# A change to a kernel

A Trainium2 kernel in Tile for eight cores. Each change is traced through the code before it is run; then its result is given, and at the end why.

## The inputs

From the reference program:

~~~python
D_MODEL = 2048
BATCH = 1
SEQ = 256
DEPTH = 1
ATTN_WIDTH = D_MODEL // 2
ATTN_HEAD_DIM = 128
N_ATTN_HEADS = ATTN_WIDTH // ATTN_HEAD_DIM
SSM_WIDTH = D_MODEL - ATTN_WIDTH
SSM_HEAD_DIM = 64
N_SSM_HEADS = SSM_WIDTH // SSM_HEAD_DIM
N_SSM_GROUPS = 2
SSM_HEADS_PER_GROUP = N_SSM_HEADS // N_SSM_GROUPS
D_STATE = 128
SSM_CONV = 4
SSM_CHUNK = 256
SSM_CONV_CH = SSM_WIDTH + 2 * N_SSM_GROUPS * D_STATE
MOBA_BLOCK = 256
MOBA_TOPK = 3
MOBA_Q_CHUNK = 32
REL_BUCKETS = 32
REL_MAX_DIST = 128
FFN_DIM = 5632
FFN_CONV = 3
IN_COLS = 3 * ATTN_WIDTH + 2 * SSM_WIDTH + 2 * N_SSM_GROUPS * D_STATE + N_SSM_HEADS
EPS = 1e-6
kernel_name = 'hymba_moba_ssd_convffn_adaln'
_drawn_inputs = setup_float32
def setup_float32(seed: int = 0) -> dict:
    key = jax.random.key(0)
    ks = jax.random.split(key, 24)
    f32 = jnp.float32
    nrm = lambda k, shape, sc: jax.random.normal(k, shape, f32) * sc
    dt0 = jnp.exp(jax.random.uniform(ks[10], (DEPTH, N_SSM_HEADS), f32)
                  * (math.log(0.1) - math.log(0.001)) + math.log(0.001))
    return {
        'x': nrm(ks[0], (BATCH, SEQ, D_MODEL), 1.0),
        'c': nrm(ks[1], (BATCH, D_MODEL), 1.0),
        'w_ada': nrm(ks[2], (DEPTH, D_MODEL, 6 * D_MODEL), 0.5 * D_MODEL ** -0.5),
        'b_ada': nrm(ks[3], (DEPTH, 6 * D_MODEL), 0.01),
        'norm_mix_g': 1.0 + nrm(ks[4], (DEPTH, D_MODEL), 0.05),
        'w_in': nrm(ks[5], (DEPTH, D_MODEL, IN_COLS), D_MODEL ** -0.5),
        'rel_bias': nrm(ks[6], (REL_BUCKETS, N_ATTN_HEADS), 0.2),
        'attn_norm_g': 1.0 + nrm(ks[7], (DEPTH, ATTN_WIDTH), 0.05),
        'conv_ssm_w': nrm(ks[8], (DEPTH, SSM_CONV, SSM_CONV_CH), SSM_CONV ** -0.5),
        'conv_ssm_b': nrm(ks[9], (DEPTH, SSM_CONV_CH), 0.01),
        'dt_bias': dt0 + jnp.log(-jnp.expm1(-dt0)),
        'a_log': jnp.log(jax.random.uniform(ks[11], (DEPTH, N_SSM_HEADS), f32, 1.0, 16.0)),
        'd_skip': 1.0 + nrm(ks[12], (DEPTH, N_SSM_HEADS), 0.1),
        'ssm_norm_g': 1.0 + nrm(ks[13], (DEPTH, SSM_WIDTH), 0.05),
        'w_out': nrm(ks[14], (DEPTH, ATTN_WIDTH + SSM_WIDTH, D_MODEL), (ATTN_WIDTH + SSM_WIDTH) ** -0.5),
        'norm_ffn_g': 1.0 + nrm(ks[15], (DEPTH, D_MODEL), 0.05),
        'w_up': nrm(ks[16], (DEPTH, D_MODEL, 2 * FFN_DIM), D_MODEL ** -0.5),
        'conv_ffn_w': nrm(ks[17], (DEPTH, FFN_CONV, 2 * FFN_DIM), FFN_CONV ** -0.5),
        'conv_ffn_b': nrm(ks[18], (DEPTH, 2 * FFN_DIM), 0.01),
        'w_down': nrm(ks[19], (DEPTH, FFN_DIM, D_MODEL), FFN_DIM ** -0.5),
        'final_norm_g': 1.0 + nrm(ks[20], (D_MODEL,), 0.05),
    }
def setup_float32(seed=0):
    import zlib
    import numpy as np
    out = dict(_drawn_inputs(seed))
    spreads = {}
    factors = {'b_ada': 3.818,
     'norm_mix_g': 3.261,
     'rel_bias': 2.914,
     'attn_norm_g': 5.412,
     'conv_ssm_b': 21.467,
     'd_skip': 111.785,
     'ssm_norm_g': 4.974,
     'norm_ffn_g': 3.674,
     'conv_ffn_b': 8.0}
    for name, (base, spread) in spreads.items():
        noise = np.random.default_rng([zlib.crc32(name.encode()), seed]).standard_normal(out[name].shape)
        drawn = base * np.exp(spread * noise) if base else spread * noise
        out[name] = __import__('jax').numpy.asarray(drawn.astype(out[name].dtype))
    for name, factor in factors.items():
        out[name] = (out[name] * factor).astype(out[name].dtype)
    return out
def setup_inputs():
    return {k: jnp.asarray(v).astype(jnp.bfloat16) for k, v in setup_float32(0).items()}
~~~

## The kernel

This version passes the check below.

~~~python
import math
import ml_dtypes
import numpy as np
import concourse.bass as bass
from concourse import mybir
BF = mybir.dt.bfloat16
F32 = mybir.dt.float32
AF = mybir.ActivationFunctionType
OP = mybir.AluOpType
AX = mybir.AxisListType
ET = mybir.EngineType
NEG = -1.0e30
EPS = 1e-6
D = 2048
S = 256
KT = 16
FF = 5632
FS = 704
GROUPS = [list(range(8))]
def input_shard_spec():
    c8 = ("core_a", "core_b", "hbm")
    c4 = ("core_b", "hbm")
    return {
        "norm_mix_g": (None, c8),
        "rel_bias": (None, c4),
        "attn_norm_g": (None, c4),
        "ssm_norm_g": (None, c4),
        "dt_bias": (None, c4),
        "a_log": (None, c4),
        "d_skip": (None, c4),
        "w_out": (None, None, c8),
        "norm_ffn_g": (None, c8),
        "w_down": (None, None, c8),
        "final_norm_g": (c8,),
    }
def _const_tables():
    i = np.arange(128)
    ident = np.eye(128, dtype=np.float32)
    flip = np.ascontiguousarray(ident[::-1])
    ones = np.ones((128, 128), np.float32)
    upper = (i[:, None] <= i[None, :]).astype(np.float32)
    big = np.concatenate([ident, flip, upper, ones, upper], axis=1)
    hot = np.zeros((33, 384), np.float32)
    m = np.arange(383)
    dist = 255 - m
    n = np.maximum(dist, 0)
    nf = np.maximum(n, 16).astype(np.float32)
    large = 16 + (np.log(nf / np.float32(16)) / np.float32(math.log(128 / 16)) * np.float32(16)).astype(np.int32)
    large = np.minimum(large, 31)
    bucket = np.where(n < 16, n, large)
    for j in range(383):
        if dist[j] >= 0:
            hot[bucket[j], j] = 1.0
        else:
            hot[32, j] = NEG
    selm = np.zeros((8, 4 * 128), np.float32)
    selm[0:4, 0:128] = 1.0 / 1024
    selm[4:6, 128:256] = 1.0 / 512
    selm[6:8, 256:384] = 1.0 / 512
    selm[:, 384:512] = 1.0 / 2048
    b = ml_dtypes.bfloat16
    return big.astype(b), hot.astype(b), selm.astype(b)
def kernel(tc, ins, outs):
    nc = tc.nc
    big_np, hot_np, sel_np = _const_tables()
    big_d = nc.inline_tensor(big_np, name="k_big")
    hot_d = nc.inline_tensor(hot_np, name="k_hot")
    sel_d = nc.inline_tensor(sel_np, name="k_sel")
    u_d = nc.dram_tensor("u_scratch", [2, 384], BF)
    x, c = ins["x"], ins["c"]
    w_ada, w_in, w_up = ins["w_ada"], ins["w_in"], ins["w_up"]
    w_out, w_down = ins["w_out"], ins["w_down"]
    pid = nc.partition_id()
    sync_dep = mybir.DependencyInfo(mybir.DependencyClass.Sync, mybir.DependencyReason.DATA)
    with (
        tc.sbuf_pool(name="sb", bufs=1) as sb,
        tc.psum_pool(name="ps", bufs=6) as psp,
        tc.psum_pool(name="acc", bufs=1) as accp,
    ):
        cnt = [0]
        def T(shape, dt=BF, name=None, tag=None, **kw):
            cnt[0] += 1
            nm = name or f"t{cnt[0]}"
            return sb.tile(shape, dt, name=nm, tag=tag or nm, **kw)
        def PS(dt=F32, name=None):
            cnt[0] += 1
            return psp.tile([128, 512 if dt == F32 else 1024], dt, name=name or f"p{cnt[0]}", tag="bank")
        dn = [accp.tile([128, 512], F32, name=f"dn{i}") for i in range(2)]
        def busy(n):
            for _ in range(n):
                nc.tensor.matmul(dn[1][:, 0:512], ident, big[:, 0:512], start=True, stop=True)
        def spin(n):
            for _ in range(n):
                nc.tensor.matmul(dn[1][:, 0:1], ident, big[:, 0:1], start=True, stop=True)
        weights = []
        def wload(out, in_, eng=None, depth=4):
            i = (eng or nc.sync).dma_start(out=out, in_=in_)
            if depth and len(weights) >= depth:
                tc.add_manual_dep(i.ins, weights[-depth].ins.name, sync_dep, reason="pace")
            weights.append(i)
            return i
        c_sb = T([16, 128], name="c_sb")
        nc.scalar.dma_start(out=c_sb[:], in_=c[0, :].rearrange("(k p) -> k p", p=128))
        big = T([128, 640], name="big")
        nc.scalar.dma_start(out=big[:], in_=big_d[:, :])
        ident = big[:, 0:128]
        flip = big[:, 128:256]
        upper = big[:, 256:384]
        ones = big[:, 384:512]
        tri_full = big[:, 256:512]
        gmask = big[:, 256:640]
        ada_src = w_ada[0].rearrange("(k p) (n c) -> p k n c", p=128, c=D)
        ada = {}
        def load_ada(kind, depth, parts=range(4), after=None):
            if kind not in ada:
                ada[kind] = T([128, KT, 256], name=f"ada{kind}", tag="ada" if kind != 5 else "H", bufs=3 if kind != 5 else 2)
            t = ada[kind]
            for h in parts:
                i = wload(t[:, 4 * h : 4 * h + 4, :], ada_src[:, 4 * h : 4 * h + 4, kind, bass.ds(pid * 256, 256)], depth=depth)
                if after is not None and h == parts[0]:
                    tc.add_manual_dep(i.ins, after.ins.name, sync_dep, reason="leave the DMA queues to the exchange")
        x_sb = T([128, 2, D], name="x_sb", tag="x0")
        for i in range(2):
            nc.sync.dma_start(out=x_sb[:, i, :], in_=x[0, 128 * i : 128 * i + 128, :])
        load_ada(1, 0)
        rows1 = T([16, 128], name="rows1")
        nc.sync.dma_start(
            out=rows1[0:12, :],
            in_=ins["b_ada"][0].rearrange("(n c) -> n c", c=D)[:, bass.ds(pid * 256, 256)].rearrange("n (i p) -> n i p", p=128),
        )
        nc.sync.dma_start(out=rows1[12:14, :], in_=ins["norm_mix_g"][0].rearrange("(i p) -> i p", p=128))
        nc.sync.dma_start(out=rows1[14:16, :], in_=ins["norm_ffn_g"][0].rearrange("(i p) -> i p", p=128))
        load_ada(0, 0)
        a = pid // 4
        arm_index = {e: 1 - a for e in (ET.PE, ET.Activation, ET.DVE)}
        j4 = pid % 4
        g2 = j4 // 2
        w_in_t = w_in[0].rearrange("(k p) c -> p k c", p=128)
        win = T([128, KT, 768], name="win", tag="A")
        wdt = T([128, KT, 4], name="wdt")
        off = [
            pid * 256 + a * 2048,
            pid * 256 + a * 2048 + 1024,
            nc.s_assert_within((1 - a) * (j4 * 256) + a * (g2 * 128 + 3072) + 2048, 2048, 5248, skip_runtime_bounds_check_because="pid is in range(8)"),
            nc.s_assert_within((1 - a) * (j4 * 256) + a * (g2 * 128 + 3200) + 2176, 2176, 5504, skip_runtime_bounds_check_because="pid is in range(8)"),
        ]
        wid = [256, 256, 128, 128]
        pos = [0, 256, 512, 640]
        def load_win(s_, after=None, parts=range(4)):
            kk = KT // 4
            for h in parts:
                i = wload(
                    win[:, kk * h : kk * h + kk, pos[s_] : pos[s_] + wid[s_]],
                    w_in_t[:, kk * h : kk * h + kk, bass.ds(off[s_], wid[s_])],
                )
                if after is not None and h == parts[0]:
                    tc.add_manual_dep(i.ins, after.ins.name, sync_dep, reason="leave the DMA queues to the exchange")
        load_win(0, parts=range(2))
        hot = T([33, 384], name="hot")
        rel = T([33, 2], name="rel")
        nc.gpsimd.memset(rel[:], 1.0)
        nc.gpsimd.dma_start(out=hot[:], in_=hot_d[:, :])
        nc.gpsimd.dma_start(out=rel[0:32, :], in_=ins["rel_bias"][:, :])
        rows2 = T([24, 128], name="rows2")
        cw = ins["conv_ssm_w"][0]
        cb = ins["conv_ssm_b"]
        nc.gpsimd.dma_start(out=rows2[0:8, :], in_=cw[:, bass.ds(j4 * 256, 256)].rearrange("t (i p) -> t i p", p=128))
        nc.gpsimd.dma_start(out=rows2[8:12, :], in_=cw[:, bass.ds(g2 * 128 + 1024, 128)])
        nc.gpsimd.dma_start(out=rows2[12:16, :], in_=cw[:, bass.ds(g2 * 128 + 1280, 128)])
        nc.gpsimd.dma_start(out=rows2[16:18, :], in_=cb[0:1, bass.ds(j4 * 256, 256)].rearrange("o (i p) -> (o i) p", p=128))
        nc.gpsimd.dma_start(out=rows2[18:19, :], in_=cb[0:1, bass.ds(g2 * 128 + 1024, 128)])
        nc.gpsimd.dma_start(out=rows2[19:20, :], in_=cb[0:1, bass.ds(g2 * 128 + 1280, 128)])
        nc.gpsimd.dma_start(out=rows2[20:22, :], in_=ins["attn_norm_g"][0].rearrange("(i p) -> i p", p=128))
        nc.gpsimd.dma_start(out=rows2[22:24, :], in_=ins["ssm_norm_g"][0].rearrange("(i p) -> i p", p=128))
        xo = T([128, 2, 256], name="xo")
        nc.gpsimd.dma_start(out=xo[:], in_=x[0].rearrange("(i p) d -> p i d", p=128)[:, :, bass.ds(pid * 256, 256)])
        hv = T([128, 3, 4], name="hv")
        for i, nm in enumerate(("dt_bias", "a_log", "d_skip")):
            nc.gpsimd.dma_start(out=hv[:, i, :], in_=bass.AP(ins[nm], 0, [[0, 128], [1, 4]]))
        nc.gpsimd.dma_start(out=wdt[:], in_=w_in_t[:, :, bass.ds(j4 * 4 + 5632, 4)])
        def columns(rows, n, name, dt=F32):
            p = PS(BF)
            nc.tensor.transpose(p[:, 0:n], rows[0:n, :], ident[0:n, 0:n])
            t = T([128, n], dt, name=name)
            nc.vector.tensor_copy(t[:], p[:, 0:n])
            return t
        def mod_dots(kind):
            p = PS()
            for i in range(2):
                for k in range(KT):
                    nc.tensor.matmul(p[:, i : i + 1], ada[kind][:, k, 128 * i : 128 * i + 128], sc[:, k : k + 1], start=(k == 0), stop=(k == KT - 1))
            return p
        def mod_vec(kind):
            p = mod_dots(kind)
            t = T([128, 2], F32, name=f"mod{kind}")
            nc.vector.tensor_tensor(t[:], p[:, 0:2], v1[:, 2 * kind : 2 * kind + 2], op=OP.add)
            return t
        def gather(dst, src, pattern):
            with tc.collective(replica_groups=GROUPS, shared_outs=[dst], sems=1) as cc:
                (recv,) = cc.sems
                inc = cc.remote_dma_broadcast_einops(dst, src, remote_sem=recv, repeat=pattern)
                cc.wait_inc(recv, inc, acquire=[dst])
        mark_t = T([128, 1], F32, name="mark_t")
        def gathers(*triples, marked=None, waits=()):
            mark = None
            with tc.collective(replica_groups=GROUPS, shared_outs=[t[0] for t in triples], sems=len(triples)) as cc:
                incs = []
                waited = 0
                for n, (d, s_, p_) in enumerate(triples):
                    incs.append(cc.remote_dma_broadcast_einops(d, s_, remote_sem=cc.sems[n], repeat=p_, sizes={"q": 4} if "q" in p_ else None))
                    if n == marked:
                        mark = tc.keep_in_program_order(nc.gpsimd.memset(mark_t[:], 0.0))
                    ready = len(triples) if n == len(triples) - 1 else waits[n] if waits else 0
                    for m in range(waited, ready):
                        cc.wait_inc(cc.sems[m], incs[m], acquire=[triples[m][0]])
                    waited = max(waited, ready)
            return mark
        sc = T([128, 16], name="sc")
        ce = T([128, 16], F32, name="ce")
        gs = T([128, 2, 2], F32, name="gs")
        gsa = T([128, 8, 2, 2], F32, name="gsa")
        junk = T([128, D], name="junk", tag="wo")
        ss = T([128, 2], F32, name="ss")
        rs = T([128, 2], F32, name="rs")
        eps_t = T([128, 1], F32, name="eps_t")
        xT = T([128, KT, S], name="xT", tag="H", bufs=2)
        hT = T([128, KT, S], name="hT", tag="H", bufs=2)
        scr = T([128, 8 * 2 * 258], name="scr", tag="E2")
        dg = scr[:, 0:2048].rearrange("p (i c) -> p i c", i=16)
        u_sb = T([2, 384], name="u_sb")
        bias_r = T([128, 2, 256], name="bias_r")
        xoT = T([128, 2, S], name="xoT")
        pad = T([128, 4, 4 + S], name="pad")
        identf = T([128, 128], F32, name="identf")
        with tc.manual_schedule(engines={ET.PE, ET.Activation, ET.DVE, ET.Pool}):
            nc.vector.memset(eps_t[:], EPS)
            nc.gpsimd.memset(pad[:], 0.0)
            nc.gpsimd.tensor_copy(identf[:], ident)
            nc.scalar.preload_act_table_set("natural_log_exp_and_others")
            pc = PS(BF)
            nc.tensor.transpose(pc[:, 0:16], c_sb[:], ident[0:16, 0:16])
            nc.scalar.activation(ce[:], pc[:, 0:16], AF.Exp, scale=-1.0)
            nc.vector.tensor_scalar(ce[:], ce[:], 1.0, None, op0=OP.add)
            nc.vector.reciprocal(ce[:], ce[:])
            nc.vector.tensor_tensor(sc[:], ce[:], pc[:, 0:16], op=OP.mult)
            spin(48)
            busy(12)
            for i in range(2):
                nc.scalar.activation(junk[:], x_sb[:, i, :], AF.Square, accum_out=ss[:, i : i + 1])
                nc.scalar.activation(rs[:, i : i + 1], ss[:, i : i + 1], AF.Ln, bias=eps_t[:], scale=1.0 / D)
                nc.scalar.activation(rs[:, i : i + 1], rs[:, i : i + 1], AF.Exp, scale=-0.5)
                nc.vector.tensor_scalar(x_sb[:, i, :], x_sb[:, i, :], rs[:, i : i + 1], None, op0=OP.mult)
            v1 = columns(rows1, 16, "v1")
            m1 = mod_vec(1)
            nc.vector.scalar_tensor_tensor(gs[:, 0, :], m1[:], 1.0, v1[:, 12:14], op0=OP.add, op1=OP.mult)
            def turn_x(q):
                p = PS(BF)
                for kk in range(4):
                    for i in range(2):
                        k = 4 * q + kk
                        nc.tensor.transpose(p[:, 256 * kk + 128 * i : 256 * kk + 128 * i + 128], x_sb[:, i, 128 * k : 128 * k + 128], ident)
                dst = xT[:, 4 * q : 4 * q + 4, :].rearrange("p k t -> p (k t)")
                if q % 2:
                    nc.vector.tensor_copy(dst, p[:])
                else:
                    nc.scalar.copy(dst, p[:])
            def shift_dots(k0, k1):
                for k in range(k0, k1):
                    for i in range(2):
                        nc.tensor.matmul(p0[i][:, 0:1], ada[0][:, k, 128 * i : 128 * i + 128], sc[:, k : k + 1], start=(k == 0), stop=(k == KT - 1))
            turn_x(0)
            turn_x(1)
            p0 = [PS() for i in range(2)]
            turn_x(2)
            shift_dots(0, 8)
            turn_x(3)
            shift_dots(8, KT)
            for i in range(2):
                gs_done = nc.vector.tensor_tensor(gs[:, 1, i : i + 1], p0[i][:, 0:1], v1[:, i : i + 1], op=OP.add)
            load_win(0, gs_done, parts=(2, 3))
            load_win(2)
            load_win(3)
            load_win(1)
            v2 = columns(rows2, 24, "v2")
            pu = PS()
            nc.tensor.matmul(pu[0:2, 0:384], rel[:], hot[:], start=True, stop=True)
            nc.vector.tensor_copy(u_sb[:], pu[0:2, 0:384])
            gather(gsa[:], gs[:], "R p a b -> S p R a b")
            nc.gpsimd.dma_start(out=u_d[:, :], in_=u_sb[:])
            pxo = PS(BF)
            for dt_ in range(2):
                for i in range(2):
                    nc.tensor.transpose(pxo[:, 256 * dt_ + 128 * i : 256 * dt_ + 128 * i + 128], xo[:, i, 128 * dt_ : 128 * dt_ + 128], ident)
            nc.vector.tensor_copy(xoT[:].rearrange("p a t -> p (a t)"), pxo[:, 0:512])
            busy(5)
            for k in range(KT):
                s1 = gsa[:, k // 2, 0, k % 2 : k % 2 + 1]
                s2 = gsa[:, k // 2, 1, k % 2 : k % 2 + 1]
                if k % 3 == 2:
                    nc.scalar.activation(hT[:, k, :], xT[:, k, :], AF.Identity, bias=s2, scale=s1)
                else:
                    nc.vector.tensor_scalar(hT[:, k, :], xT[:, k, :], s1, s2, op0=OP.mult, op1=OP.add)
            for i in range(8):
                nc.gpsimd.tensor_scalar(dg[:, i, :], ident, v2[:, i : i + 1], None, op0=OP.mult)
            nc.gpsimd.dma_start(out=bias_r[:], in_=bass.AP(u_d, 0, [[1, 128], [384, 2], [1, 256]]))
            for i in range(8, 16):
                nc.gpsimd.tensor_scalar(dg[:, i, :], ident, v2[:, i : i + 1], None, op0=OP.mult)
            sel = T([8, 512], name="sel")
            nc.gpsimd.dma_start(out=sel[:], in_=sel_d[:, :])
            rows3 = T([44, 128], name="rows3")
            fw = ins["conv_ffn_w"][0].rearrange("t (g c) -> t g c", c=FF)
            fb = ins["conv_ffn_b"].rearrange("t (g c) -> t g c", c=FF)
            for g in range(2):
                nc.gpsimd.dma_start(out=rows3[15 * g : 15 * g + 15, :], in_=fw[:, g, bass.ds(pid * FS, 640)].rearrange("t (i p) -> t i p", p=128))
                nc.gpsimd.dma_start(out=rows3[33 + 5 * g : 38 + 5 * g, :], in_=fb[0, g : g + 1, bass.ds(pid * FS, 640)].rearrange("o (i p) -> (o i) p", p=128))
            nc.gpsimd.dma_start(out=rows3[30:33, :].rearrange("t (g c) -> t g c", g=2), in_=fw[:, :, bass.ds(pid * FS + 640, 64)])
            nc.gpsimd.dma_start(out=rows3[43:44, :].rearrange("t (g c) -> t g c", g=2), in_=fb[:, :, bass.ds(pid * FS + 640, 64)])
            fin_g = T([128, 256], name="fin_g")
            nc.gpsimd.dma_start(out=fin_g[:], in_=bass.AP(ins["final_norm_g"], 0, [[0, 128], [1, 256]]))
        load_ada(2, 4)
        load_ada(4, 4)
        load_ada(3, 4)
        wo = T([128, KT, 256], name="wo", tag="wo")
        def load_out(h, after=None):
            i = wload(wo[:, 4 * h : 4 * h + 4, :], w_out[0].rearrange("(k p) c -> p k c", p=128)[:, 4 * h : 4 * h + 4, :])
            if after is not None:
                tc.add_manual_dep(i.ins, after.ins.name, sync_dep, reason="leave the DMA queues to the exchange")
        load_out(0)
        load_out(1)
        load_out(2)
        load_out(3)
        load_ada(5, 4, range(2))
        wu = T([128, KT, 2, FS], name="wu")
        wu_src = w_up[0].rearrange("(k p) (g c) -> p k g c", p=128, c=FF)
        def load_up(c0, c1, after=None, first=0, parts=range(8)):
            for g in range(2):
                for kq in range(4):
                    if 4 * g + kq not in parts:
                        continue
                    i = wload(wu[:, 4 * kq : 4 * kq + 4, g, c0:c1], wu_src[:, 4 * kq : 4 * kq + 4, g, bass.ds(pid * FS + c0, c1 - c0)])
                    if after is not None and 4 * g + kq == first:
                        tc.add_manual_dep(i.ins, after.ins.name, sync_dep, reason="leave the DMA queues to the exchange")
        pay1 = [T([128, S], name=f"pay1_{h}") for h in range(2)]
        st1 = T([1, 2, S], name="st1")
        def proj(p, c0, w=128, o0=0):
            for k in range(KT):
                nc.tensor.matmul(p[:, o0 : o0 + S], win[:, k, c0 : c0 + w], hT[:, k, :], start=(k == 0), stop=(k == KT - 1))
        def hilo(dst, p):
            nc.scalar.copy(dst[:, 0, :], p)
            return nc.vector.tensor_tensor(dst[:, 1, :], p, dst[:, 0, :], op=OP.subtract)
        mods = {k: T([128, 2], F32, name=f"mod{k}") for k in (2, 3, 4, 5)}
        def mod_add(kind, p):
            nc.vector.tensor_tensor(mods[kind][:], p[:, 0:2], v1[:, 2 * kind : 2 * kind + 2], op=OP.add)
        def attn_arm():
            qk = T([128, 4, S], name="qk")
            v_sb = T([128, 2, 256], name="v_sb")
            sq = T([128, 2, S], name="sqa")
            mx = T([128, 4], F32, name="mx")
            sm = T([128, 4], F32, name="sm")
            prs = [T([128, 384], name=f"pr{h}") for h in range(2)]
            pTs = [T([128, 384], name=f"pT{h}") for h in range(2)]
            spans = ((0, 256), (256, 384))
            def qk_proj(m):
                p = PS()
                proj(p, 128 * m)
                if m < 2:
                    nc.scalar.activation(qk[:, m, :], p[:, 0:S], AF.Identity, scale=128.0**-0.5)
                else:
                    nc.vector.tensor_copy(qk[:, m, :], p[:, 0:S])
            def logits(h):
                ps_ = PS()
                nc.tensor.matmul(ps_[:, 0:256], flip, bias_r[:, h, :], start=True, stop=False)
                nc.tensor.matmul(ps_[:, 0:256], qk[:, h, 128:256], qk[:, 2 + h, :], start=False, stop=True)
                nc.tensor.matmul(ps_[:, 256:384], flip, bias_r[:, h, 128:256], start=True, stop=False)
                nc.tensor.matmul(ps_[:, 256:384], qk[:, h, 0:128], qk[:, 2 + h, 0:128], start=False, stop=True)
                for i, (lo, hi) in enumerate(spans):
                    n = 2 * h + i
                    nc.vector.tensor_reduce(mx[:, n : n + 1], ps_[:, lo:hi], axis=AX.X, op=OP.max, negate=True)
                    nc.scalar.activation(prs[h][:, lo:hi], ps_[:, lo:hi], AF.Exp, bias=mx[:, n : n + 1], accum_out=sm[:, n : n + 1])
            def norm(h):
                nc.vector.reciprocal(sm[:, 2 * h : 2 * h + 2], sm[:, 2 * h : 2 * h + 2])
                for i, (lo, hi) in enumerate(spans):
                    nc.vector.tensor_scalar(prs[h][:, lo:hi], prs[h][:, lo:hi], sm[:, 2 * h + i : 2 * h + i + 1], None, op0=OP.mult)
            def vproj(i):
                p = PS()
                for k in range(KT):
                    nc.tensor.matmul(p[:, 0:256], hT[:, k, 128 * i : 128 * i + 128], win[:, k, 512:768], start=(k == 0), stop=(k == KT - 1))
                nc.scalar.copy(v_sb[:, i, :], p[:, 0:256])
            def turn(h):
                pt = PS(BF)
                nc.tensor.transpose(pt[:, 0:128], prs[h][:, 256:384], ident)
                nc.tensor.transpose(pt[:, 128:256], prs[h][:, 0:128], ident)
                nc.tensor.transpose(pt[:, 256:384], prs[h][:, 128:256], ident)
                nc.vector.tensor_copy(pTs[h][:], pt[:, 0:384])
            def pv(h):
                po = PS()
                nc.tensor.matmul(po[:, 0:256], v_sb[:, 0, 128 * h : 128 * h + 128], pTs[h][:, 0:256], start=True, stop=False)
                nc.tensor.matmul(po[:, 128:256], v_sb[:, 1, 128 * h : 128 * h + 128], pTs[h][:, 256:384], start=False, stop=True)
                nc.scalar.activation(sq[:, h, :], po[:, 0:256], AF.Square)
                nc.vector.tensor_scalar(pay1[h][:], po[:, 0:256], v2[:, 20 + h : 21 + h], None, op0=OP.mult)
                nc.tensor.matmul(pstat[0:1, 0:256], ones[:, 0:1], sq[:, h, :], start=(h == 0), stop=(h == 1))
            qk_proj(0)
            qk_proj(1)
            vproj(0)
            vproj(1)
            qk_proj(2)
            logits(0)
            qk_proj(3)
            logits(1)
            norm(0)
            norm(1)
            mod_add(2, mod_dots(2))
            mod_add(4, mod_dots(4))
            pstat = PS()
            turn(0)
            turn(1)
            pv(0)
            pv(1)
            hilo(st1, pstat[0:1, 0:256])
            mod_add(3, mod_dots(3))
            busy(14)
            for _ in range(6):
                nc.vector.memset(sm[:, 0:1], 0.0)
        def ssm_arm():
            dsk = T([128, 2], F32, name="dsk")
            ea = T([128, 4], F32, name="ea")
            nc.scalar.activation(ea[:], hv[:, 1, :], AF.Exp)
            vd = T([128, 2, 4], F32, name="vd")
            va = T([128, 2, 4], F32, name="va")
            dtv = T([128, 2, 4], F32, name="dtv")
            adt = T([128, 2, 4], F32, name="adt")
            ah = T([128, 2, 4], name="ah")
            al = T([128, 2, 4], name="al")
            xbc = T([128, 4, S], name="xbc")
            def conv_in(m, c0):
                p = PS()
                proj(p, c0)
                nc.vector.tensor_copy(pad[:, m, 4 : 4 + S], p[:, 0:S])
            def conv(m):
                p2 = PS()
                for t in range(4):
                    nc.tensor.matmul(p2[:, 0:S], dg[:, (2 * t + m if m < 2 else 4 * m + t), :], pad[:, m, 1 + t : 1 + t + S], start=(t == 0), stop=(t == 3))
                nc.scalar.activation(xbc[:, m, :], p2[:, 0:S], AF.Silu, bias=v2[:, 16 + m : 17 + m])
            conv_in(0, 0)
            pd4 = PS()
            for k in range(KT):
                nc.tensor.matmul(pd4[0:4, 0:S], wdt[:, k, :], hT[:, k, :], start=(k == 0), stop=(k == KT - 1))
            d4 = T([4, S], F32, name="d4")
            nc.scalar.copy(d4[:], pd4[0:4, 0:S])
            conv_in(1, 128)
            pd = PS()
            for i in range(2):
                nc.tensor.transpose(pd[:, 4 * i : 4 * i + 4], d4[:, 128 * i : 128 * i + 128], identf[0:4, 0:4])
            for i in range(2):
                nc.vector.tensor_tensor(vd[:, i, :], pd[:, 4 * i : 4 * i + 4], hv[:, 0, :], op=OP.add)
            nc.scalar.activation(va[:], vd[:], AF.Abs)
            nc.scalar.activation(va[:], va[:], AF.Exp, scale=-1.0)
            nc.scalar.activation(va[:], va[:], AF.Ln, bias=1.0)
            for h in range(4):
                nc.vector.tensor_copy(dsk[64 * (h % 2) : 64 * (h % 2) + 64, h // 2 : h // 2 + 1], hv[64 * (h % 2) : 64 * (h % 2) + 64, 2, h : h + 1])
            nc.vector.scalar_tensor_tensor(dtv[:], vd[:], 0.0, va[:], op0=OP.max, op1=OP.add)
            for i in range(2):
                nc.vector.scalar_tensor_tensor(adt[:, i, :], dtv[:, i, :], -1.0, ea[:], op0=OP.mult, op1=OP.mult)
            nc.vector.tensor_copy(ah[:], adt[:])
            nc.vector.tensor_tensor(al[:], adt[:], ah[:], op=OP.subtract)
            ab = scr[:, 2048:4096].rearrange("p (q i h c) -> p q i h c", q=2, i=2, h=4)
            for q_, srcq in enumerate((ah, al)):
                for i in range(2):
                    nc.vector.tensor_copy(ab[:, q_, i], srcq[:, i, :].unsqueeze(2).to_broadcast([128, 4, 128]))
            conv_in(2, 512)
            pa = PS()
            for q_, srcq in enumerate((ah, al)):
                nc.tensor.matmul(pa[:, 0:4], upper, srcq[:, 0, :], start=(q_ == 0), stop=(q_ == 1))
            for q_, srcq in enumerate((ah, al)):
                nc.tensor.matmul(pa[:, 4:8], ones, srcq[:, 0, :], start=(q_ == 0), stop=False)
                nc.tensor.matmul(pa[:, 4:8], upper, srcq[:, 1, :], start=False, stop=(q_ == 1))
            acs = T([128, 8], F32, name="acs")
            nc.vector.tensor_copy(acs[:], pa[:, 0:8])
            Lt = []
            for h in range(4):
                pe_ = PS()
                for q_ in range(2):
                    nc.tensor.matmul(pe_[:, 0:256], ab[:, q_, 0, h, :], tri_full, start=(q_ == 0), stop=False)
                    nc.tensor.matmul(pe_[:, 128:256], ab[:, q_, 1, h, :], upper, start=False, stop=(q_ == 1))
                e = T([128, 384], F32, name=f"le{h}", tag="le", bufs=2)
                nc.vector.tensor_scalar(e[:, 0:256], pe_[:, 0:256], acs[:, h : h + 1], 0.0, op0=OP.subtract, op1=OP.min)
                nc.vector.tensor_scalar(e[:, 256:384], pe_[:, 128:256], acs[:, 4 + h : 5 + h], 0.0, op0=OP.subtract, op1=OP.min)
                L = T([128, 384], name=f"L{h}")
                nc.scalar.activation(L[:], e[:], AF.Exp)
                Lt.append(L)
            conv(0)
            conv(1)
            conv_in(3, 640)
            conv(2)
            zs = T([128, 2, S], name="zs")
            X = T([128, 2, 4, 64], name="X")
            sq = T([128, 2, S], name="sqs")
            ys = [T([128, S], F32, name=f"y{m}") for m in range(2)]
            pstat = PS()
            def zproj(m):
                p = PS()
                proj(p, 256 + 128 * m)
                nc.scalar.activation(zs[:, m, :], p[:, 0:S], AF.Silu)
            def tokens(m):
                px = PS(BF)
                for i in range(2):
                    nc.tensor.transpose(px[:, 128 * i : 128 * i + 128], xbc[:, m, 128 * i : 128 * i + 128], ident)
                nc.vector.tensor_tensor(
                    X[:, :, 2 * m : 2 * m + 2, :], px[:, 0:256].rearrange("p (i h d) -> p i h d", i=2, h=2),
                    dtv[:, :, 2 * m : 2 * m + 2].unsqueeze(3).to_broadcast([128, 2, 2, 64]), op=OP.mult,
                )
            def mix(m):
                py = PS()
                for hh in range(2):
                    h = 2 * m + hh
                    o = py[64 * hh : 64 * hh + 64, :]
                    nc.tensor.matmul(o[:, 0:256], X[:, 0, h, :], Lt[h][:, 0:256], start=True, stop=False)
                    nc.tensor.matmul(o[:, 128:256], X[:, 1, h, :], Lt[h][:, 256:384], start=False, stop=True)
                nc.vector.scalar_tensor_tensor(ys[m][:], xbc[:, m, :], dsk[:, m : m + 1], py[:, 0:256], op0=OP.mult, op1=OP.add)
            def finish(m):
                nc.vector.tensor_tensor(ys[m][:], ys[m][:], zs[:, m, :], op=OP.mult)
                nc.scalar.activation(sq[:, m, :], ys[m][:], AF.Square)
                nc.vector.tensor_scalar(pay1[m][:], ys[m][:], v2[:, 22 + m : 23 + m], None, op0=OP.mult)
            def stat(m):
                nc.tensor.matmul(pstat[0:1, 0:256], ones[:, 0:1], sq[:, m, :], start=(m == 0), stop=(m == 1))
            zproj(0)
            conv(3)
            tokens(0)
            tokens(1)
            pg = PS()
            nc.tensor.matmul(pg[:, 0:256], xbc[:, 2, 0:128], xbc[:, 3, :], start=True, stop=True)
            nc.tensor.matmul(pg[:, 256:384], xbc[:, 2, 128:256], xbc[:, 3, 128:256], start=True, stop=True)
            G = T([128, 384], name="G")
            nc.vector.tensor_tensor(G[:], pg[:, 0:384], gmask, op=OP.mult)
            for h in range(4):
                nc.vector.tensor_tensor(Lt[h][:], Lt[h][:], G[:], op=OP.mult)
            zproj(1)
            mix(0)
            finish(0)
            mix(1)
            finish(1)
            p2_ = mod_dots(2)
            p4_ = mod_dots(4)
            p3_ = mod_dots(3)
            stat(0)
            stat(1)
            hilo(st1, pstat[0:1, 0:256])
            mod_add(2, p2_)
            mod_add(4, p4_)
            mod_add(3, p3_)
            busy(14)
            nc.scalar.preload_act_table_set("natural_log_exp_and_others")
        with tc.manual_schedule(engines={ET.PE, ET.Activation, ET.DVE}):
            for arm in tc.Switch(arm_index, 2):
                if arm == 1:
                    attn_arm()
                else:
                    ssm_arm()
        ev1 = [T([128, 8, S], name=f"ev1_{h}", tag=f"x{h}") for h in range(2)]
        sv1 = T([8, 2, S], name="sv1")
        sent = gathers(
            (ev1[0][:], pay1[0][:], "R p t -> S p R t"),
            (ev1[1][:], pay1[1][:], "R p t -> S p R t"),
            (sv1[:], st1[:], "R p a t -> S (R p) a t"),
            marked=2,
        )
        mid = tc.manual_schedule(engines={ET.PE, ET.Activation, ET.DVE})
        mid.__enter__()
        gate_m, scale_f, shift_f = mods[2], mods[4], mods[3]
        gsf = T([128, 2], F32, name="gsf")
        nc.vector.scalar_tensor_tensor(gsf[:], scale_f[:], 1.0, v1[:, 14:16], op0=OP.add, op1=OP.mult)
        load_ada(5, 4, range(2, 4), sent)
        load_up(0, 256, parts=range(7))
        xog = T([128, 2, S], F32, name="xog")
        for i in range(2):
            nc.vector.tensor_scalar(xog[:, i, :], xoT[:, i, :], gsf[:, i : i + 1], None, op0=OP.mult)
        def sum_stat(p, n, sv):
            for q_ in range(2):
                nc.tensor.matmul(p, sel[:, 128 * n : 128 * n + 128], sv[:, q_, :], start=(q_ == 0), stop=(q_ == 1))
        def rstd(dst, p):
            nc.scalar.activation(dst, p, AF.Ln, bias=eps_t[:])
            nc.scalar.activation(dst, dst, AF.Exp, scale=-0.5)
        x1 = T([128, 2, S], F32, name="x1")
        pay2 = [T([128, 258], name=f"pay2_{i}") for i in range(2)]
        st2 = T([1, 2, S], name="st2")
        sq2 = T([128, 2, S], name="sq2", tag="sqa")
        for i in range(2):
            nc.vector.tensor_copy(pay2[i][:, 256:258], shift_f[:, i : i + 1].to_broadcast([128, 2]))
        lnv = T([128, 2, S], F32, name="lnv")
        ln0 = T([128, S], F32, name="ln0", tag="v_sb")
        ratio = T([128, 2, S], name="ratio", tag="X")
        R0 = T([128, S], F32, name="R0", tag="bias_r")
        pp = [PS() for i in range(2)]
        def out_mm(r0, r1, i, first, last):
            ks = [(r, h) for h in range(2) for r in range(r0, r1)]
            for q_, (r, h) in enumerate(ks):
                nc.tensor.matmul(
                    pp[i][:, 0:S], wo[:, 2 * r + h, 128 * i : 128 * i + 128], ev1[h][:, r, :],
                    start=(first and q_ == 0), stop=(last and q_ == len(ks) - 1),
                )
        pr0 = PS()
        sum_stat(pr0[:, 0:256], 0, sv1)
        pr1 = PS()
        for g in range(2):
            sum_stat(pr1[:, 256 * g : 256 * g + 256], 1 + g, sv1)
        nc.scalar.activation(ln0[:], pr0[:, 0:256], AF.Ln, bias=eps_t[:])
        for g in range(2):
            nc.scalar.activation(lnv[:, g, :], pr1[:, 256 * g : 256 * g + 256], AF.Ln, bias=eps_t[:])
            nc.vector.tensor_tensor(lnv[:, g, :], lnv[:, g, :], ln0[:], op=OP.subtract)
        for g in range(2):
            nc.scalar.activation(ratio[:, g, :], lnv[:, g, :], AF.Exp, scale=-0.5)
        nc.scalar.activation(R0[:], ln0[:], AF.Exp, scale=-0.5)
        for i in range(2):
            out_mm(0, 4, i, True, False)
        for g in range(2):
            for h in range(2):
                pair = ev1[h][:, 4 + 2 * g : 6 + 2 * g, :]
                nc.vector.tensor_tensor(pair, pair, ratio[:, g : g + 1, :].to_broadcast([128, 2, S]), op=OP.mult)
            for i in range(2):
                out_mm(4 + 2 * g, 6 + 2 * g, i, False, g == 1)
        tm = T([128, 2, S], F32, name="tm", tag="qk")
        for i in range(2):
            x1_near = nc.vector.scalar_tensor_tensor(tm[:, i, :], pp[i][:, 0:S], gate_m[:, i : i + 1], R0[:], op0=OP.mult, op1=OP.mult)
            nc.vector.scalar_tensor_tensor(pay2[i][:, 0:S], tm[:, i, :], gsf[:, i : i + 1], xog[:, i, :], op0=OP.mult, op1=OP.add)
        for i in range(2):
            nc.vector.tensor_tensor(x1[:, i, :], tm[:, i, :], xoT[:, i, :], op=OP.add)
            nc.scalar.activation(sq2[:, i, :], x1[:, i, :], AF.Square)
        v3 = columns(rows3, 44, "v3")
        def tap(t, idx):
            j = 15 * (idx // 5) + 5 * t + idx % 5 if idx < 10 else 30 + t
            return v3[:, j : j + 1]
        wsum = T([128, 11], F32, name="wsum")
        for g0, st_ in ((0, 0), (5, 15)):
            nc.vector.tensor_tensor(wsum[:, g0 : g0 + 5], v3[:, st_ : st_ + 5], v3[:, st_ + 5 : st_ + 10], op=OP.add)
            nc.vector.tensor_tensor(wsum[:, g0 : g0 + 5], wsum[:, g0 : g0 + 5], v3[:, st_ + 10 : st_ + 15], op=OP.add)
        nc.vector.tensor_tensor(wsum[:, 10:11], v3[:, 30:31], v3[:, 31:32], op=OP.add)
        nc.vector.tensor_tensor(wsum[:, 10:11], wsum[:, 10:11], v3[:, 32:33], op=OP.add)
        p5_ = mod_dots(5)
        busy(6)
        pst2 = PS()
        for i in range(2):
            nc.tensor.matmul(pst2[0:1, 0:S], ones[:, 0:1], sq2[:, i, :], start=(i == 0), stop=(i == 1))
        hilo(st2, pst2[0:1, 0:S])
        x1t = T([128, 2, 256], F32, name="x1t", tag="xbc")
        def turn_x1():
            for tt in range(2):
                px1 = PS()
                for i in range(2):
                    nc.tensor.transpose(px1[:, 128 * i : 128 * i + 128], x1[:, i, 128 * tt : 128 * tt + 128], identf[:])
                nc.scalar.copy(x1t[:, tt, :], px1[:, 0:256])
        gfb = T([128, 256], F32, name="gfb", tag="zs")
        gds = [T([128, 128], name=f"gd{g}") for g in range(2)]
        mod_add(5, p5_)
        for g in range(2):
            nc.vector.tensor_scalar(gds[g][:], ident, mods[5][:, g : g + 1], None, op0=OP.mult)
        ev2 = [T([128, 8, 258], name=f"ev2_{i}", tag=f"E{2 + i}") for i in range(2)]
        sv2 = T([8, 2, S], name="sv2")
        sent = gathers(
            (ev2[0][:], pay2[0][:], "R p t -> S p R t"),
            (ev2[1][:], pay2[1][:], "R p t -> S p R t"),
            (sv2[:], st2[:], "R p a t -> S (R p) a t"),
            marked=1,
            waits=(0, 2),
        )
        mid.__exit__(None, None, None)
        load_up(0, 256, sent, 7, parts=(7,))
        load_up(256, 704)
        wd = T([128, 8, 6, 256], name="wd", tag="A")
        wd_src = w_down[0].rearrange("(r f) c -> f r c", r=8)
        for i in range(5):
            for rh in range(2):
                wload(wd[:, 4 * rh : 4 * rh + 4, i, :], wd_src[128 * i : 128 * i + 128, 4 * rh : 4 * rh + 4, :])
        for r in range(8):
            wload(wd[16 * r : 16 * r + 16, 0:4, 5, :], w_down[0, FS * r + 640 : FS * r + 704, :].rearrange("(q p) c -> p q c", q=4))
        Rf = T([128, S], F32, name="Rf")
        wm = T([128, KT, 2, 64], name="wm")
        def up_tile(idx):
            p = PS()
            for q_ in range(KT):
                h, r = q_ // 8, q_ % 8
                k = 2 * r + h
                if idx == 0 and q_ == 8:
                    turn_x1()
                if idx < 5:
                    lhs = wu[:, k, 0, 128 * idx : 128 * idx + 128]
                elif idx < 10:
                    lhs = wu[:, k, 1, 128 * (idx - 5) : 128 * (idx - 5) + 128]
                else:
                    lhs = wm[:, k, :, :].rearrange("p g c -> p (g c)")
                nc.tensor.matmul(p[:, 0:257], lhs, ev2[h][:, r, 0:257], start=(q_ == 0), stop=(q_ == KT - 1))
            return p
        def conv_tile(n, idx, p):
            u = T([128, 4 + S], name=f"u{n}", tag="u", bufs=4)
            nc.vector.tensor_scalar(u[:, 2:4], p[:, 256:257].to_broadcast([128, 2]), -1.0, None, op0=OP.mult)
            bia = T([128, 1], F32, name=f"bia{n}", tag="bia", bufs=4)
            nc.vector.scalar_tensor_tensor(bia[:], p[:, 256:257], wsum[:, idx : idx + 1], v3[:, 33 + idx : 34 + idx], op0=OP.mult, op1=OP.add)
            nc.vector.tensor_tensor(u[:, 4 : 4 + S], p[:, 0:S], Rf[:], op=OP.mult)
            o = T([128, S], name=f"cv{n}", tag="cv", bufs=4)
            if n < 10:
                nc.scalar.activation(o[:], u[:, 4 : 4 + S], AF.Identity, bias=bia[:], scale=tap(2, idx))
            else:
                nc.vector.tensor_scalar(o[:], u[:, 4 : 4 + S], tap(2, idx), bia[:], op0=OP.mult, op1=OP.add)
            nc.vector.scalar_tensor_tensor(o[:], u[:, 3 : 3 + S], tap(1, idx), o[:], op0=OP.mult, op1=OP.add)
            nc.vector.scalar_tensor_tensor(o[:], u[:, 2 : 2 + S], tap(0, idx), o[:], op0=OP.mult, op1=OP.add)
            return o
        evs = {}
        block = []
        n_up = 0
        for j_, i in enumerate(range(6)):
            at = T([128, S], name=f"at{i}", tag=f"L{i}" if i < 4 else None)
            sg = T([128, S], name=f"sg{i}", tag="sg", bufs=2)
            if j_ % 2 == 0:
                evp = T([128, 2, 8, S], name=f"ev3_{j_}", tag="H" if j_ < 4 else "ev3", bufs=2 if j_ < 4 else 1)
            ev = evp[:, j_ % 2]
            if i < 5:
                pg_ = up_tile(i) if i not in (1, 3) else pg_next
                if i == 2:
                    pg_next = up_tile(3)
                pv_ = up_tile(5 + i)
                if i == 0:
                    pg_next = up_tile(1)
                    prf = PS()
                    sum_stat(prf[:, 0:256], 3, sv2)
                    rstd(Rf[:], prf[:, 0:256])
                    tc.keep_in_program_order(nc.scalar.preload_act_table(AF.Silu))
                og = conv_tile(n_up, i, pg_)
                ov = conv_tile(n_up + 1, 5 + i, pv_)
                if i == 1:
                    for g in range(2):
                        tc.keep_in_program_order(nc.scalar.copy(wm[:, :, g, :], wu[:, :, g, 640:704]))
                n_up += 2
                nc.scalar.activation(sg[:], og[:], AF.Silu)
                nc.vector.tensor_tensor(at[:], sg[:], ov[:], op=OP.mult)
            else:
                om = conv_tile(n_up, 10, up_tile(10))
                n_up += 1
                vv = T([64, S], name="vlow")
                nc.vector.tensor_copy(vv[:], om[64:128, :])
                nc.scalar.activation(sg[0:64, :], om[0:64, :], AF.Silu)
                nc.vector.tensor_tensor(at[0:64, :], sg[0:64, :], vv[:], op=OP.mult)
            evs[i] = ev
            if i < 5:
                block.append((ev, at[:], "R p t -> S p R t"))
            else:
                block.append((ev[:, 0:4, :], at[0:64, :], "R (q p) t -> S (R p) q t"))
        with tc.manual_schedule(engines={ET.Pool}):
            gathers(*block, waits=(0, 0, 0, 3, 3))
        tc.keep_in_program_order(nc.scalar.preload_act_table_set("natural_log_exp_and_others"))
        order = (0, 1, 2, 3, 4, 5)
        def down(tt, tiles):
            for i in tiles:
                ev = evs[i]
                n_ = 8 if i < 5 else 4
                for r in range(n_):
                    nc.tensor.matmul(
                        dn[tt][:, 0:256], ev[:, r, 128 * tt : 128 * tt + 128], wd[:, r, i, :],
                        start=(i == 0 and r == 0), stop=(i == order[-1] and r == n_ - 1),
                    )
        with tc.manual_schedule(engines={ET.PE, ET.DVE}):
            down(0, order[:3])
            pgf = PS()
            for g in range(2):
                nc.tensor.matmul(pgf[:, 128 * g : 128 * g + 128], ones, gds[g][:], start=True, stop=True)
            nc.vector.tensor_copy(gfb[:], pgf[:, 0:256])
            down(1, order[:2])
            down(0, order[3:])
            down(1, order[2:])
        ot = T([128, 2, 8, 256], name="ot", tag="wo")
        pay4, ev4, st4, stat4, sf = [], [], [], [], []
        for tt in range(2):
            pay4.append(T([128, 256], name=f"pay4_{tt}"))
            ev4.append(T([128, 8, 256], name=f"ev4_{tt}", tag=f"x{tt}"))
            st4.append(T([128, 8], F32, name=f"st4_{tt}"))
            stat4.append(T([128, 1], F32, name=f"stat4_{tt}"))
            sf.append(T([128, 1], F32, name=f"sf{tt}"))
        def residual(tt):
            jk = T([128, 256], name=f"jk{tt}")
            x2 = T([128, 256], F32, name=f"x2_{tt}", tag=f"y{tt}")
            nc.vector.tensor_tensor(x2[:], dn[tt][:, 0:256], gfb[:], op=OP.mult)
            nc.vector.tensor_tensor(x2[:], x2[:], x1t[:, tt, :], op=OP.add)
            nc.vector.tensor_tensor(pay4[tt][:], x2[:], fin_g[:], op=OP.mult)
            nc.scalar.activation(jk[:], x2[:], AF.Square, accum_out=stat4[tt][:])
        def exchange(tt, spans):
            gathers(
                (st4[tt][:], stat4[tt][:], "R p a -> S p (R a)"),
                *[(ev4[tt][lo:hi], pay4[tt][lo:hi, :], "R p t -> S p R t") for lo, hi in spans],
            )
        def last_rstd(tt):
            nc.vector.tensor_reduce(sf[tt][:], st4[tt][:], axis=AX.X, op=OP.add)
            nc.scalar.activation(sf[tt][:], sf[tt][:], AF.Ln, bias=eps_t[:], scale=1.0 / D)
            nc.scalar.activation(sf[tt][:], sf[tt][:], AF.Exp, scale=-0.5)
        def scale_dve(tt, lo, hi):
            nc.vector.tensor_scalar(ot[lo:hi, tt, 0:6, :], ev4[tt][lo:hi, 0:6, :], sf[tt][lo:hi], None, op0=OP.mult)
        def scale_act(tt, lo, hi):
            nc.scalar.activation(ot[lo:hi, tt, 6:8, :], ev4[tt][lo:hi, 6:8, :], AF.Identity, scale=sf[tt][lo:hi])
        def store(tt, lo, hi):
            nc.sync.dma_start(out=outs[0][0, 128 * tt + lo : 128 * tt + hi, :], in_=ot[lo:hi, tt].rearrange("p r d -> p (r d)"))
        halves = ((0, 64), (64, 128))
        with tc.manual_schedule(engines={ET.DVE, ET.Activation}):
            residual(0)
            exchange(0, ((0, 128),))
            last_rstd(0)
            scale_act(0, 0, 128)
            residual(1)
            scale_dve(0, 0, 128)
            exchange(1, halves)
            store(0, 0, 128)
            last_rstd(1)
            for lo, hi in halves:
                scale_dve(1, lo, hi)
                scale_act(1, lo, hi)
                store(1, lo, hi)
~~~

## The check

Each version is built for the chip and then run in the instruction-level simulator with its race detector on. The run must end, and the outputs must be finite and agree with the reference within bounds. A version can fail by a data race, a semaphore race, a deadlock, NaN or inf, wrong values, a read of memory that it has not written, or a refusal by the build. The simulator fills memory that was never written with NaN and refuses most reads of bytes that still belong to an earlier tile. Tile gives a tile its slot at its first write; tiles of one tag take their slots in the order in which the code first writes them, while other ready work may be reordered; a deadlock over slots is found when the kernel is built.

## Change 1, to the kernel above

~~~diff
--- before.py
+++ after.py
@@ -727,7 +727,7 @@
                 ov = conv_tile(n_up + 1, 5 + i, pv_)
                 if i == 1:
                     for g in range(2):
-                        tc.keep_in_program_order(nc.scalar.copy(wm[:, :, g, :], wu[:, :, g, 640:704]))
+                        tc.keep_in_program_order(nc.gpsimd.tensor_copy(wm[:, :, g, :], wu[:, :, g, 640:704]))
                 n_up += 2
                 nc.scalar.activation(sg[:], og[:], AF.Silu)
                 nc.vector.tensor_tensor(at[:], sg[:], ov[:], op=OP.mult)
~~~

### Trace

1. The diff has one hunk, in the `if i == 1:` branch of the up loop.
   - `nc.scalar.copy(wm[:, :, g, :], wu[:, :, g, 640:704])` becomes `nc.gpsimd.tensor_copy` on the same operands, still inside `tc.keep_in_program_order`, for g = 0 and 1.
   - It touches SBUF tiles `wm` [128, 16, 2, 64] and `wu` [128, 16, 2, 704]. No tag, shape, PSUM bank or index changes. ACT loses two instructions and Pool gains two.

2. Are the operands legal on Pool? Both tiles come from `T`, so from `sb`, and are bf16. Each copy reads [128, 16, 64] with row step 1408 elements and writes [128, 16, 64] with step 128. Both start at partition 0 with step one along the last dim. The Trainium skill denies GpSimd PSUM and lists `tensor_copy` among its memory operations. The values are unchanged, since this is bf16 to bf16. Closed.

3. Who writes the bytes read? Columns 640:704 come from `load_up(256, 704)`: eight DMAs, g in 0..1 and kq in 0..3, each covering four k. For g = 0 the copy needs the four DMAs with g = 0, and for g = 1 the other four. They are traced before the loop, so Tile's dependency tracking makes Pool wait for them.

4. Who reads `wm`? Only `up_tile(10)`, at i = 5, through `lhs = wm[:, k, :, :].rearrange("p g c -> p (g c)")` for k = 0..15. Both halves are written at i = 1, earlier in the trace. The first matmul takes a cross-engine wait on Pool instead of ACT. `wm` has its own tag and one tile, so no slot is recycled. The two copies write disjoint 64-column halves. No unwritten byte is read.

5. Could Pool block itself? Before the copies it holds the second exchange: `gathers(..., marked=1, waits=(0, 2))`. There n = 0 sends, n = 1 sends, places the mark and then waits on sems 0 and 1, and n = 2 sends and waits on sem 2. The load `load_up(0, 256, sent, 7, parts=(7,))` needs `sent`, the memset placed before those waits. The later loads are paced by `weights[-depth]`, which leads back to that mark and to earlier loads. None needs a Pool instruction after the copies. No cycle here.

6. Could the copies hold back the third exchange for ever? `gathers(*block, waits=(0, 0, 0, 3, 3))` is traced after the loop, and so after the copies. Its sends need `at0`..`at5`. `at5` needs `up_tile(10)`, hence `wm`, hence the copies, which lie earlier on the same queue. Had the copies followed the send of `at5`, its wait for `at5` would close a cycle; that send's dependence on `wm` puts them ahead of it.

7. Do peers matter? Each core's copies take data only from its local `wu` loads, though on Pool they stand behind the second exchange. Those need the local mark, not a receipt in the third exchange. A late copy delays sends but cannot make two cores wait on each other. The `H` slots for `ev3_0` and `ev3_2` wait for readers of `xT`, `hT` and `ada5`, none of which reads `wm`.

8. What about neighbours on the engines? The Trainium skill warns that consecutive Pool instructions are no barrier between Q7 cores. Here each core copies its own 16 partitions, and neither copy reads the other's output. A DVE instruction in a 2-port mode may block Pool through the shared port, which costs time only. On ACT, the removed copies sat after `preload_act_table(AF.Silu)` and before the Silu of i = 1; they set no state that later activations need.

9. Does `keep_in_program_order` accept a Pool instruction? `gathers` already wraps `nc.gpsimd.memset(mark_t[:], 0.0)` in it. That use sits inside a collective, while this one is outside any block; the internals of the call are not printed, so a small doubt remains.

10. Weighing: no fault was found. The riskiest new access is the Pool write of `wm`, traced ahead of the third exchange. It closes because `at5`, and so its send, needs the copies, and the `wu` loads need no Pool instruction after the copies. The forecast is a pass with unchanged values; a deadlock from Pool ordering is the remaining risk.

Verdict before the run: it passes the check (chance of passing: 88 in 100).

### Result

The version passed the check.

## Why change 1 passed

A near version read memory that it had not written, or went out of bounds:

~~~text
concourse.bass_interp.WorkerFailure: Worker process crashed during simulation: 1 (exit code 1), 2 (exit code 1), 3 (exit code 1), 4 (exit code 1), 5 (exit code 1), 6 (exit code 1), 7 (exit code 1), 8 (exit code 1)
Worker 1 raised RuntimeError: Attempt to read data for sbuf tensor wm_1376 (id: 115) accessed memory that's uninitialized
(The other workers' errors are in this exception's `raised`, and on stderr.)
~~~

From that version to this one:

~~~diff
--- before.py
+++ after.py
@@ -726,4 +726,7 @@
                 og = conv_tile(n_up, i, pg_)
                 ov = conv_tile(n_up + 1, 5 + i, pv_)
+                if i == 1:
+                    for g in range(2):
+                        tc.keep_in_program_order(nc.gpsimd.tensor_copy(wm[:, :, g, :], wu[:, :, g, 640:704]))
                 n_up += 2
                 nc.scalar.activation(sg[:], og[:], AF.Silu)
@@ -742,6 +745,4 @@
                 block.append((ev[:, 0:4, :], at[0:64, :], "R (q p) t -> S (R p) q t"))
         with tc.manual_schedule(engines={ET.Pool}):
-            for g in range(2):
-                nc.gpsimd.tensor_copy(wm[:, :, g, :], wu[:, :, g, 640:704])
             gathers(*block, waits=(0, 0, 0, 3, 3))
         tc.keep_in_program_order(nc.scalar.preload_act_table_set("natural_log_exp_and_others"))
~~~

The change moves the `wm` copies from ACT to Pool. The place where it could break is whether `wm` is written, in traced order, before `lhs = wm[:, k, :, :].rearrange("p g c -> p (g c)")` reads it in `up_tile(10)` at i = 5. The new lines stand under `if i == 1:`, so both 64-column halves are recorded as written before that read. Tile tracks a read after a write from its access history, so the first such matmul waits for Pool.

The near version put the same two `nc.gpsimd.tensor_copy` calls after the loop, in the block just before `gathers(*block, waits=(0, 0, 0, 3, 3))`. There `up_tile(10)` was traced with no earlier writer of `wm`, so nothing made it wait. Its message names `wm_1376` as uninitialized; the reading instruction is not named, but the only reader of `wm` in the code is the matmul of `up_tile(10)`. The rule comes from the code's order of tracing and Tile's dependency tracking, with the message as evidence.

The copies also precede the exchange's last send on Pool, which needs `at5` and so `wm`. The operands are SBUF only, which the skill pages allow GpSimd.

On a chip. No chip run of this version is shown, and a pass in the simulator leaves that open.

The trace in hindsight. The forecast was right. Step 4 decided it: `wm` is written at i = 1, before its only reader at i = 5.

Step 5 is false at "n = 1 sends, places the mark and then waits on sems 0 and 1", and so is its account of Pool holding a wait on sem 2. `cc.wait_inc` here has no `block_collective=True`, so it executes nothing on Pool; later accesses of the acquired buffers wait. The finding of no cycle stands.

The doubt in step 9, resting on the unprinted `keep_in_program_order`, is settled by the run for this use.

To carry over. When a copy that fills a tile moves to another engine or place, check that it is still traced before the tile's first read, and ahead of any send on its new queue that depends on that read.
